# A change to a kernel

A Trainium2 kernel in Tile for eight cores. Each change is traced through the code before it is run; then its result is given, and at the end why.

## The inputs

From the reference program:

~~~python
D_MODEL = 2048
BATCH = 1
SEQ = 256
DEPTH = 1
N_META = 16
GLA_HEADS = 4
GLA_KDIM = D_MODEL // 2
GLA_VDIM = D_MODEL
GLA_DK = GLA_KDIM // GLA_HEADS
GLA_DV = GLA_VDIM // GLA_HEADS
GLA_GATE_RANK = 16
GLA_GATE_TAU = 16.0
GLA_CHUNK = 64
MLA_HEADS = D_MODEL // 128
MLA_Q_LORA = D_MODEL // 4
MLA_KV_LORA = D_MODEL // 4
MLA_NOPE = 128
MLA_ROPE = 64
MLA_QK = MLA_NOPE + MLA_ROPE
MLA_V = 128
ROPE_THETA = 10000.0
Q_BLOCK = 128
FF_HIDDEN = -(-(8 * D_MODEL) // (3 * 256)) * 256
EPS = 1e-6
IN_SPLITS = (GLA_KDIM, GLA_KDIM, GLA_VDIM, GLA_VDIM, GLA_GATE_RANK,
             MLA_Q_LORA, MLA_KV_LORA, MLA_ROPE, D_MODEL, D_MODEL)
N_IN = sum(IN_SPLITS)
kernel_name = "hybrid_gla_mla_gated_block"
_drawn_inputs = setup_float32
def setup_float32(seed: int = 0) -> dict:
    key = jax.random.key(0)
    ks = jax.random.split(key, 20)
    f32 = jnp.float32
    def nrm(k, shape, fan_in):
        return jax.random.normal(k, shape, f32) * (fan_in ** -0.5)
    def gain(k, shape):
        return 1.0 + 0.02 * jax.random.normal(k, shape, f32)
    return {
        "x": jax.random.normal(ks[0], (BATCH, SEQ, D_MODEL), f32),
        "meta_tokens": jax.random.normal(ks[1], (N_META, D_MODEL), f32),
        "norm1_g": gain(ks[2], (DEPTH, D_MODEL)),
        "w_in": nrm(ks[3], (DEPTH, D_MODEL, N_IN), D_MODEL),
        "gla_gate_w2": nrm(ks[4], (DEPTH, GLA_GATE_RANK, GLA_KDIM), GLA_GATE_RANK),
        "gla_gate_b": 0.1 * jax.random.normal(ks[5], (DEPTH, GLA_KDIM), f32),
        "gla_onorm_g": gain(ks[6], (DEPTH, GLA_DV)),
        "w_branch_a": nrm(ks[7], (DEPTH, GLA_VDIM, D_MODEL), GLA_VDIM),
        "q_a_norm_g": gain(ks[8], (DEPTH, MLA_Q_LORA)),
        "w_uq": nrm(ks[9], (DEPTH, MLA_Q_LORA, MLA_HEADS * MLA_QK), MLA_Q_LORA),
        "kv_a_norm_g": gain(ks[10], (DEPTH, MLA_KV_LORA)),
        "w_ukv": nrm(ks[11], (DEPTH, MLA_KV_LORA, MLA_HEADS * (MLA_NOPE + MLA_V)), MLA_KV_LORA),
        "q_norm_g": gain(ks[12], (DEPTH, MLA_QK)),
        "k_norm_g": gain(ks[13], (DEPTH, MLA_QK)),
        "w_branch_b": nrm(ks[14], (DEPTH, MLA_HEADS * MLA_V, D_MODEL), MLA_HEADS * MLA_V),
        "w_out": nrm(ks[15], (DEPTH, D_MODEL, D_MODEL), D_MODEL),
        "norm2_g": gain(ks[16], (DEPTH, D_MODEL)),
        "w_gate_up": nrm(ks[17], (DEPTH, D_MODEL, 2 * FF_HIDDEN), D_MODEL),
        "w_down": nrm(ks[18], (DEPTH, FF_HIDDEN, D_MODEL), FF_HIDDEN),
    }
def setup_float32(seed=0):
    import zlib
    import numpy as np
    out = dict(_drawn_inputs(seed))
    spreads = {}
    factors = {'norm1_g': 3.769,
     'gla_gate_b': 3.622,
     'gla_onorm_g': 7.954,
     'q_a_norm_g': 8.0,
     'kv_a_norm_g': 8.0,
     'q_norm_g': 8.0,
     'k_norm_g': 8.0,
     'norm2_g': 13.071}
    for name, (base, spread) in spreads.items():
        noise = np.random.default_rng([zlib.crc32(name.encode()), seed]).standard_normal(out[name].shape)
        drawn = base * np.exp(spread * noise) if base else spread * noise
        out[name] = __import__('jax').numpy.asarray(drawn.astype(out[name].dtype))
    for name, factor in factors.items():
        out[name] = (out[name] * factor).astype(out[name].dtype)
    return out
def setup_inputs():
    return {k: jnp.asarray(v).astype(jnp.bfloat16) for k, v in setup_float32(0).items()}
~~~

## The kernel

This version passes the check below.

~~~python
import numpy as np
import ml_dtypes
from concourse import mybir, bass
F32, BF, FH = mybir.dt.float32, mybir.dt.bfloat16, mybir.dt.float16
AF = mybir.ActivationFunctionType
OP = mybir.AluOpType
EPS = 1e-6
ACT_SET = "natural_log_exp_and_others"
ALL = ("core_a", "core_b", "hbm")
L, NM = 272, 16
DEPTH = 4
SILU_SET = "silu_and_others"
def input_shard_spec():
    return {
        "gla_gate_w2": (None, None, ("core_a", "core_b")),
        "gla_gate_b": (None, ("core_a", "core_b")),
        "gla_onorm_g": (None, "hbm"),
        "w_branch_a": (None, None, ALL),
        "w_uq": (None, None, ALL),
        "w_ukv": (None, None, ALL),
        "w_branch_b": (None, None, ALL),
        "w_out": (None, None, ALL),
        "norm2_g": (None, ALL),
        "w_down": (None, None, ALL),
    }
def _consts():
    bf = ml_dtypes.bfloat16
    i = np.arange(128)
    cb = np.zeros((128, 128 * 3 + 514 + 272), np.float32)
    cb[:, 0:128] = np.eye(128)
    cb[:, 128:256] = 1.0
    cb[:, 256:384] = np.where(i[None, :] <= i[:, None], 0.0, -1e30)
    s = np.arange(272)
    t = np.arange(256) + NM
    chunk = lambda p: np.where(p < NM, -1, (p - NM) // 64)
    m = ((s[:, None] <= t[None, :]) & (chunk(s)[:, None] <= chunk(t)[None, :])).astype(np.float32)
    cb[:, 384:640] = m[0:128]
    cb[:, 640:832] = m[128:256, 64:]
    cb[0:16, 832:896] = m[256:272, 192:]
    cb[0:64, 896] = 1.0
    cb[64:128, 897] = 1.0
    ch = np.zeros((128, 400), np.float32)
    ch[:, 384:400] = i[:, None] // 8 == np.arange(16)[None, :]
    ch[:, 0:128] = np.eye(128)
    for j in range(128):
        ch[j % 64, 128 + j] = 1.0
        ch[(j % 64 + 32) % 64, 256 + j] = 1.0
    cf = np.zeros((128, 2 * 272), np.float32)
    inv = 1.0 / (10000.0 ** (np.arange(0, 64, 2, dtype=np.float32) / 64))
    ang = np.arange(L, dtype=np.float32)[None, :] * inv[:, None].astype(np.float32)
    for j in range(128):
        q = j % 64
        cf[j, 0:272] = np.cos(ang[q % 32])
        cf[j, 272:544] = np.sin(ang[q % 32]) * (-1.0 if q < 32 else 1.0)
    cb[:, 898:1170] = 1.0
    cb[:, [898 + p for p in (0, 16, 80, 144, 208)]] = 0.0
    c8 = np.zeros((8, 8, 388), np.float32)
    for c in range(8):
        c8[c, c, 0] = 1.0
        c8[c, 0:4, 1] = 1.0
        c8[c, 4:8, 2] = 1.0
        c8[c, 4:8, 4:132] = 1.0
        c8[c, (c // 2) * 2:(c // 2) * 2 + 2, 132:260] = 1.0
        c8[c, :, 260:388] = 1.0
    cs = np.zeros((8, 128, 2), np.float32)
    cs[0::2] = 1 / 16
    cs[1::2] = (-1 / 16, 1.0)
    return cb.astype(bf), ch.astype(np.float16), cf, c8, cs
def kernel(tc, ins, outs):
    nc = tc.nc
    V, A, P, S, G = nc.vector, nc.scalar, nc.tensor, nc.sync, nc.gpsimd
    out = outs[0]
    cbn, chn, cfn, c8n, csn = _consts()
    cb_d, ch_d = nc.inline_tensor(cbn, name="cb_d"), nc.inline_tensor(chn, name="ch_d")
    cf_d, c8_d = nc.inline_tensor(cfn, name="cf_d"), nc.inline_tensor(c8n.reshape(64, 388), name="c8_d")
    cs_d = nc.inline_tensor(csn.reshape(1024, 2), name="cs_d")
    pid = S.partition_id()
    head = pid // 2
    with (
        tc.sbuf_pool(name="sb", bufs=1) as sb,
        tc.sbuf_pool(name="ar", bufs=1) as ar,
        tc.psum_pool(name="ps", bufs=1) as pp,
        nc.allow_non_contiguous_dma(reason="small column slices"),
        nc.allow_low_precision(reason="bf16 activations"),
        tc.manual_schedule(engines={mybir.EngineType.PE, mybir.EngineType.DVE, mybir.EngineType.Activation,
                                   mybir.EngineType.SP, mybir.EngineType.Pool}),
    ):
        def T(name, shape, dt, **kw):
            return sb.tile(shape, dt, name=name, **kw)
        KB = 1024
        base = {"x": 0, "x2": 0, "x3": 0, "w": 24 * KB, "w2": 24 * KB, "v": 44 * KB, "v2": 44 * KB,
                "j": 68 * KB, "h": 72 * KB, "g": 81 * KB, "t": 89 * KB, "t2": 89 * KB}
        pos = dict(base)
        size = {F32: 4, BF: 2, FH: 2}
        def E(reg, name, shape, dt, bufs=1):
            n = int(np.prod(shape[1:])) * size[dt]
            n = (n + 31) // 32 * 32
            t = ar.tile(shape, dt, name=name, offset=pos[reg], bufs=bufs)
            pos[reg] += n * bufs
            return t
        def PS(dt=F32, cols=512):
            return pp.tile([128, cols], dt, name="acc", tag="acc", bufs=8)
        def PT(dt):
            return pp.tile([128, 1024], dt, name="tp", tag="acc", bufs=8)
        def mm(o, l, r, start=True, stop=True):
            P.matmul(o, lhsT=l, rhs=r, start=start, stop=stop, skip_group_check=True)
        A.preload_act_table_set(ACT_SET)
        def rsq(o, i, eps, scale=1.0):
            A.activation(o, i, AF.Ln, bias=eps, scale=scale)
            A.activation(o, o, AF.Exp, scale=-0.5)
        wrm = T("wrm", [128, 512], BF)
        V.memset(wrm[:], 0.0)
        chain = []
        def ld(o, i, depth=DEPTH, after=None):
            d = S.dma_start(out=o, in_=i)
            for dep in ([chain[-depth]] if len(chain) >= depth else []) + ([after] if after else []):
                tc.add_manual_dep(d.ins, dep.name, mybir.DependencyInfo(
                    mybir.DependencyClass.Sync, mybir.DependencyReason.DATA), reason="few loads in flight")
            chain.append(d.ins)
        def ldk(w, v, nk, step=4, depth=DEPTH, after=None):
            for k in range(0, nk, step):
                ld(w[:, k:k + step, :], v[:, k:k + step, :], depth, after)
        xt = [E("x", f"x{t}", [128, 2048], BF) for t in range(2)]
        xm = E("x", "xm", [16, 2048], BF)
        xm8 = T("xm8", [128, 256], BF)
        ch = T("ch", [128, 400], FH)
        cb = T("cb", [128, 1170], BF)
        cf = T("cf", [128, 544], F32)
        c8 = T("c8", [8, 388], F32)
        cs = T("cs", [128, 2], F32)
        grow = T("grow", [32, 128], BF)
        lrow = T("lrow", [8, 128], BF)
        rrow = T("rrow", [2, 64], BF)
        A.dma_start(out=ch[:], in_=ch_d[:, :])
        S.dma_start(out=xm8[:], in_=ins["meta_tokens"][:, :].rearrange("t (c n) -> (t c) n", c=8))
        S.dma_start(out=xm[:], in_=ins["meta_tokens"][:, :])
        for t in range(2):
            for c in range(2):
                S.dma_start(out=xt[t][:, c * 1024:(c + 1) * 1024],
                            in_=ins["x"][0, t * 128:(t + 1) * 128, c * 1024:(c + 1) * 1024])
        A.dma_start(out=grow[0:16, :], in_=ins["norm1_g"][0, :].rearrange("(k p) -> k p", p=128))
        w_in, w_gu = ins["w_in"], ins["w_gate_up"]
        def load_in(reg, name, cols, off, depth=DEPTH):
            w = E(reg, name, [128, 16, cols], BF)
            ldk(w, w_in[0, :, bass.ds(off, cols)].rearrange("(k p) n -> p k n", p=128), 16, 8 if cols < 256 else 4, depth)
            return w
        wl = load_in("w", "wl", 128, pid * 128 + 6160, 4)
        S.dma_start(out=c8[:], in_=c8_d[bass.ds(pid * 8, 8), :])
        S.dma_start(out=cs[:], in_=cs_d[bass.ds(pid * 128, 128), :])
        G.dma_start(out=lrow[0:4, :], in_=ins["q_a_norm_g"][0, :].rearrange("(k p) -> k p", p=128))
        G.dma_start(out=lrow[4:8, :], in_=ins["kv_a_norm_g"][0, :].rearrange("(k p) -> k p", p=128))
        wx = E("x", "wx", [128, 16, 80], BF)
        ld(wx[:, :, 0:64], w_in[0, :, 7184:7248].rearrange("(k p) n -> p k n", p=128), 4)
        ld(wx[:, :, 64:80], w_in[0, :, 6144:6160].rearrange("(k p) n -> p k n", p=128), 4)
        ld(cb[:], cb_d[:, :], 4)
        G.dma_start(out=grow[16:18, :], in_=ins["norm2_g"][0, :].rearrange("(k p) -> k p", p=128))
        G.dma_start(out=grow[18:20, :], in_=ins["gla_gate_b"][0, :].rearrange("(k p) -> k p", p=128))
        G.dma_start(out=grow[20:22, :], in_=ins["gla_onorm_g"][0, :].rearrange("(k p) -> k p", p=128))
        G.dma_start(out=grow[22:23, :], in_=ins["q_norm_g"][0:1, 0:128])
        G.dma_start(out=grow[23:24, :], in_=ins["k_norm_g"][0:1, 0:128])
        G.dma_start(out=rrow[0:1, :], in_=ins["q_norm_g"][0:1, 128:192])
        G.dma_start(out=rrow[1:2, :], in_=ins["k_norm_g"][0:1, 128:192])
        w2 = T("w2", [128, 256], BF)
        G.dma_start(out=w2[64:80, :], in_=ins["gla_gate_w2"][0, :, :])
        wqk = load_in("w", "wqk", 256, (pid % 2) * 1024 + head * 256)
        wuq = T("wuq", [128, 4, 384], BF)
        wukv = T("wukv", [128, 4, 512], BF)
        ldk(wuq, ins["w_uq"][0, :, :].rearrange("(k p) n -> p k n", p=128), 4, 2, 3)
        ld(cf[:], cf_d[:, :], 3)
        ldk(wukv, ins["w_ukv"][0, :, :].rearrange("(k p) n -> p k n", p=128), 4, 2, 3)
        wv = load_in("w", "wv", 256, pid * 256 + 2048)
        wr = load_in("v", "wr", 256, pid * 256 + 4096)
        wza = load_in("v", "wza", 256, pid * 256 + 7248)
        wzb = load_in("v", "wzb", 256, pid * 256 + 9296)
        def load_col(name, key, after=None):
            w = T(name, [128, 16, 256], BF)
            ldk(w, ins[key][0, :, :].rearrange("(k p) n -> p k n", p=128), 16, 4, DEPTH, after)
            return w
        identb, onesb, negm = cb[:, 0:128], cb[:, 128:256], cb[:, 256:384]
        identh, pdup, pswp = ch[:, 0:128], ch[0:64, 128:256], ch[0:64, 256:384]
        cosT, sinT, rst = cf[:, 0:272], cf[:, 272:544], cb[:, 898:1170]
        onehot, sel2, selkv = c8[:, 0:1], c8[:, 1:3], c8[:, 4:132]
        selpair, sel8 = c8[:, 132:260], c8[:, 260:388]
        zg = T("zg", [128, 8, L], FH)
        lsq = T("lsq", [8, L], F32)
        qkg = E("x", "qkg", [128, 8, 2 * L], BF)
        gsq = T("gsq", [8, 256], F32)
        hsq = [T(f"hsq{t}", [8, 128], F32) for t in range(2)]
        sem = {}
        cur = []
        def open_c(recvs):
            cx = tc.collective(replica_groups=[list(range(8))], shared_outs=[r[:] for r in recvs], sems=len(recvs))
            cc = cx.__enter__()
            sem.update({id(r): q for r, q in zip(recvs, cc.sems)})
            cur[:] = [(cx, cc)]
        def close_c():
            cur[0][0].__exit__(None, None, None)
        def gather(dst, src, pat="R p f -> S p R f", key="repeat"):
            s = sem[id(dst)]
            cc = cur[0][1]
            inc = cc.remote_dma_broadcast_einops(dst[:], src, remote_sem=s, **{key: pat})
            cc.wait_inc(s, inc, acquire=[dst[:]])
        def warm(n):
            w = PS()
            for _ in range(n):
                mm(w[:], wrm[:, 0:128], wrm[:])
        open_c([zg, lsq, qkg])
        warm(8)
        gcol = T("gcol", [128, 32], F32)
        stat = T("stat", [128, 8], F32)
        junk = E("j", "junk", [128, 1024], BF)
        dg = E("j", "dg", [128, 272], F32)
        onesf = E("j", "onesf", [128, 128], F32)
        V.memset(onesf[:], 1.0)
        hT = E("h", "hT", [128, 16, L], BF)
        toks = [(xt[0], 128, 16), (xt[1], 128, 144)]
        gb4 = lambda k, m, n: gcol[:, k:k + m].unsqueeze(2).to_broadcast([128, m, n])
        def turn(t, g):
            tp = PS()
            for k in range(4):
                kk = g * 4 + k
                mm(tp[:, k * 128:(k + 1) * 128], toks[t][0][:, kk * 128:(kk + 1) * 128], identh)
            return tp
        def put(t, g, tp):
            V.tensor_tensor(hT[:, g * 4:g * 4 + 4, toks[t][2]:toks[t][2] + 128], tp[:].rearrange("p (k n) -> p k n", k=4),
                            gb4(g * 4, 4, 128), op=OP.mult)
        def squares(t, h):
            A.activation(junk[:], xt[t][:, h * 1024:(h + 1) * 1024], AF.Square,
                         accum_out=stat[:, 2 * t + h:2 * t + h + 1])
        gpid = G.partition_id()
        ghead = gpid // 2
        A.activation(junk[:, 0:256], xm8[:], AF.Square, accum_out=stat[:, 4:5])
        gp = PS()
        mm(gp[:, 0:16], grow[0:16, :], identh[0:16, 0:16])
        V.tensor_copy(gcol[:, 0:16], gp[:, 0:16])
        A.activation(dg[:, 0:16], ch[:, 384:400], AF.Copy, scale=stat[:, 4:5])
        tm = PS()
        for k in range(16):
            mm(tm[:, k * 16:(k + 1) * 16], xm[:, k * 128:(k + 1) * 128], identh[0:16, 0:16])
        V.tensor_tensor(hT[:, :, 0:16], tm[:, 0:256].rearrange("p (k n) -> p k n", k=16), gb4(0, 16, 16), op=OP.mult)
        for t in range(2):
            for h in range(2):
                ga, gb_ = turn(t, 2 * h), turn(t, 2 * h + 1)
                put(t, 2 * h, ga)
                put(t, 2 * h + 1, gb_)
                squares(t, h)
                warm(2)
        for t in range(2):
            A.activation(stat[:, 5 + t:6 + t], stat[:, 2 * t:2 * t + 1], AF.Identity,
                         bias=stat[:, 2 * t + 1:2 * t + 2])
            A.activation(dg[:, 16 + 128 * t:144 + 128 * t], identh, AF.Copy, scale=stat[:, 5 + t:6 + t])
        lrowf = T("lrowf", [8, 128], F32)
        V.tensor_copy(lrowf[:], lrow[:])
        def proj(w, c0, m, n0=0, mid={}):
            ps = PS()
            for k in range(16):
                if k in mid:
                    mid[k]()
                mm(ps[:m, 0:L - n0], w[:, k, c0:c0 + m], hT[:, k, n0:L], k == 0, k == 15)
            return ps
        Bc = T("Bc", [128, L], F32)
        B2 = T("B2", [1, L], F32)
        def scale_row():
            bp = PS()
            mm(bp[:, 0:L], onesf[:], dg[:])
            rsq(Bc[:], bp[:, 0:L], EPS, 1 / 2048)
            V.tensor_tensor(B2[:], Bc[0:1, :], Bc[0:1, :], op=OP.mult)
        lgc = T("lgc", [128, 1], F32)
        def lat_gain():
            lg = PS()
            mm(lg[:, 0:1], lrowf[:], onehot)
            V.tensor_copy(lgc[:], lg[:, 0:1])
        def lat_mid():
            scale_row()
            lat_gain()
        ps = proj(wl, 0, 128, mid={11: lat_mid})
        zl = E("t", "zl", [128, L], FH)
        zsq = E("t", "zsq", [128, L], BF)
        V.scalar_tensor_tensor(zl[:], ps[:, 0:L], lgc[:], Bc[:], op0=OP.mult, op1=OP.mult)
        A.activation(zsq[:], ps[:, 0:L], AF.Square)
        gather(zg, zl[:])
        rgh = T("rgh", [64, 2], FH)
        gq, gbv, g2c = gcol[:, 22:23], gcol[:, 18:20], gcol[:, 16:18]
        s192, s512 = 192 ** 0.5, 512 ** 0.5
        gsc = T("gsc", [128, 4], F32)
        def gains():
            gt = PS()
            mm(gt[:, 0:24], grow[0:24, :], identh[0:24, 0:24])
            V.tensor_copy(gcol[:, 16:24], gt[:, 16:24])
            gr = PS()
            mm(gr[0:64, 0:2], rrow[:, :], identh[0:2, 0:2])
            V.tensor_copy(rgh[:], gr[0:64, 0:2])
            V.tensor_scalar(gsc[:, 0:1], gcol[:, 23:24], s192, None, op0=OP.mult)
            V.tensor_scalar(gsc[:, 1:3], gcol[:, 20:22], s512, None, op0=OP.mult)
        zs = T("zs", [1, L], F32)
        def lat_squares():
            sp = PS()
            mm(sp[0:1, 0:L], onesb[:, 0:1], zsq[:])
            V.tensor_tensor(zs[:], sp[0:1, 0:L], B2[:], op=OP.mult)
            gather(lsq, zs[:], "R p f -> S (R p) f")
        xp = proj(wx, 0, 80, mid={8: lat_squares, 12: gains})
        kl = E("t", "kl", [80, L], FH)
        V.tensor_tensor(kl[:], xp[0:80, 0:L], Bc[0:80, :], op=OP.mult)
        krq = E("t", "krq", [64, L], BF)
        A.activation(krq[:], kl[0:64, :], AF.Square)
        rgc = T("rgc", [128, 4], F32)
        def rope_gains():
            rg = PS()
            mm(rg[:, 0:2], pdup, rgh[:])
            mm(rg[:, 2:4], pswp, rgh[:])
            V.tensor_copy(rgc[:, 0:4:2], rg[:, 0:4:2])
            V.tensor_scalar(rgc[:, 1:4:2], rg[:, 1:4:2], s192, None, op0=OP.mult)
        wrs = T("wrs", [128, 4, 2, 2, 64], BF)
        uqv = wuq[:].rearrange("p k (h d) -> p k h d", h=2)
        pos["u"] = pos["t"]
        b = E("t", "b", [128, 2, L], F32)
        mn = E("t", "mn", [128, 2, L], F32)
        ln = E("t", "ln", [128, 2, L], F32)
        def gate_logits():
            for a in range(2):
                lgt = PS()
                mm(lgt[:, 0:L], w2[64:80, a * 128:(a + 1) * 128], kl[64:80, :])
                A.activation(ln[:, a, :], lgt[:, 0:L], AF.Abs, bias=gbv[:, a:a + 1])
                V.tensor_scalar(mn[:, a, :], lgt[:, 0:L], gbv[:, a:a + 1], 0.0, op0=OP.add, op1=OP.min)
                A.activation(ln[:, a, :], ln[:, a, :], AF.Exp, scale=-1.0)
                A.activation(ln[:, a, :], ln[:, a, :], AF.Ln, bias=1.0)
        qp = [proj(wqk, 0, 128, mid={8: rope_gains, 3: gate_logits})]
        kd_p, ks_p = PS(), PS()
        mm(kd_p[:, 0:L], pdup, kl[0:64, :])
        mm(ks_p[:, 0:L], pswp, kl[0:64, :])
        eb = E("t", "eb", [128, 2, L], F32)
        ec = T("ec", [128, 2, 4], F32)
        qk = E("t", "qk", [128, 2, L], BF)
        krot, krt = E("t", "krot", [128, L], F32), E("t", "krt", [128, L], F32)
        for a in range(2):
            V.tensor_tensor(mn[:, a, :], mn[:, a, :], ln[:, a, :], op=OP.subtract)
            V.tensor_tensor_scan(b[:, a, :], rst, mn[:, a, :], 0.0, op0=OP.mult, op1=OP.add)
            A.activation(eb[:, a, :], b[:, a, :], AF.Exp, scale=cs[:, 0:1])
            G.tensor_tensor(eb[:, a, :], eb[:, a, :], Bc[:], op=OP.mult)
        for h in range(2):
            V.tensor_copy(wrs[:, :, 0, h], uqv[:, :, h, 128:192])
            V.tensor_copy(wrs[:, :, 1, h, 0:32], uqv[:, :, h, 160:192])
            V.tensor_copy(wrs[:, :, 1, h, 32:64], uqv[:, :, h, 128:160])
        rcx = E("t", "rcx", [128, L], F32)
        tt = []
        def lat_norm():
            rcp = PS()
            mm(rcp[:, 0:L], selkv, lsq[:])
            t_ = PS()
            for j in range(2):
                mm(t_[:, 2 * j:2 * j + 2], lsq[:, 16 + 128 * j:144 + 128 * j], sel2)
            tt.append(t_)
            rsq(rcx[:], rcp[:, 0:L], EPS, 1 / 512)
        qp.append(proj(wqk, 128, 128, mid={8: lat_norm}))
        tt = tt[0]
        for a in range(2):
            V.scalar_tensor_tensor(qk[:, a, :], qp[a][:, 0:L], cs[:, 1:2], eb[:, a, :], op0=OP.mult, op1=OP.mult)
        zgn = E("t", "zgn", [128, 4, L], FH)
        for k in (0, 2):
            V.tensor_tensor(zgn[:, k:k + 2, :], zg[:, 4 + k:6 + k, :],
                            rcx[:].unsqueeze(1).to_broadcast([128, 2, L]), op=OP.mult)
        gather(qkg, qk[:].rearrange("p a f -> p (a f)"))
        A.activation(ec[:], b[:, :, 15:208:64], AF.Exp, scale=1 / 16)
        blk = [(0, 128), (128, 128), (256, 16)]
        eq = T("eq", [128, 2], F32)
        for t in range(2):
            V.tensor_scalar(eq[:, t:t + 1], tt[:, 2 * t:2 * t + 1], 192 * EPS / 512, 192 * EPS * EPS,
                            op0=OP.mult, op1=OP.add)
        skn = E("t", "skn", [128, 2, L], BF)
        khn = E("t", "khn", [128, 2, L], FH)
        khr = E("t", "khr", [128, L], FH)
        fr = E("t", "fr", [128, 2, L], F32)
        qn = E("t", "qn", [128, 2, 256], FH)
        sqn = E("t", "sqn", [128, 2, 256], BF)
        sqr = E("t", "sqr", [128, 256], BF)
        qrt = E("t", "qrt", [128, 2, 256], F32)
        qro = E("t", "qro", [128, 256], FH)
        vm = E("t", "vm", [128, 3, 256], BF)
        vT = E("t", "vT", [128, 2, L], BF)
        vt = E("t", "vt", [128, 3, 256], BF)
        kps = []
        def kup(h):
            kp = PS()
            kps.append(kp)
            for k in range(4):
                mm(kp[:, 0:L], wukv[:, k, h * 256:h * 256 + 128], zgn[:, k, :], k == 0, k == 3)
            A.activation(skn[:, h, :], kp[:, 0:L], AF.Square)
        def kfac(h):
            s2 = PS()
            mm(s2[:, 0:L], onesb[0:64, :], krq[:], True, False)
            mm(s2[:, 0:L], onesb, skn[:, h, :], False, True)
            rsq(fr[:, h, :], s2[:, 0:L], 192 * EPS)
        def kfin(h):
            V.scalar_tensor_tensor(khn[:, h, :], kps[h][:, 0:L], gsc[:, 0:1], fr[:, h, :], op0=OP.mult, op1=OP.mult)
            hs = slice(64 * h, 64 * h + 64)
            V.tensor_tensor(khr[hs, :], krot[hs, :], fr[hs, h, :], op=OP.mult)
        def qup(h):
            ps = PS()
            for k in range(4):
                mm(ps[:, 0:256], wuq[:, k, h * 192:h * 192 + 128], zg[:, k, 16:], k == 0, k == 3)
            A.activation(sqn[:, h, :], ps[:, 0:256], AF.Square)
            A.activation(qn[:, h, :], ps[:, 0:256], AF.Copy, scale=gq)
        def qrope(u):
            ps = PS()
            for k in range(4):
                mm(ps[:, 0:256], wrs[:, k, u].rearrange("p h d -> p (h d)"), zg[:, k, 16:], k == 0, k == 3)
            if u == 0:
                A.activation(sqr[:], ps[:, 0:256], AF.Square)
            V.scalar_tensor_tensor(qrt[:, u, :], ps[:, 0:256], rgc[:, 2 * u:2 * u + 1], (cosT, sinT)[u][:, 16:],
                                   op0=OP.mult, op1=OP.mult)
        qup(0)
        qup(1)
        qrope(0)
        qrope(1)
        V.scalar_tensor_tensor(krot[:], kd_p[:, 0:L], rgc[:, 1:2], cosT, op0=OP.mult, op1=OP.mult)
        V.scalar_tensor_tensor(krt[:], ks_p[:, 0:L], rgc[:, 3:4], sinT, op0=OP.mult, op1=OP.mult)
        G.tensor_tensor(krot[:], krot[:], krt[:], op=OP.add)
        V.tensor_tensor(qro[:], qrt[:, 0, :], qrt[:, 1, :], op=OP.add)
        kup(0)
        kup(1)
        kfac(0)
        kfac(1)
        kfin(0)
        qs_p = PS()
        for t in range(2):
            for h in range(2):
                o = qs_p[:, 2 * t + h:2 * t + h + 1]
                mm(o, sqn[:, h, t * 128:(t + 1) * 128], onesb[:, 0:1], True, False)
                mm(o, sqr[:, t * 128:(t + 1) * 128], cb[:, 896 + h:897 + h], False, True)
        kfin(1)
        rq = T("rq", [128, 4], F32)
        for t in range(2):
            rsq(rq[:, 2 * t:2 * t + 2], qs_p[:, 2 * t:2 * t + 2], eq[:, t:t + 1])
        kvv = wukv[:].rearrange("p k (h d) -> p k h d", h=2)
        for j, (s0, n) in enumerate(blk):
            ps = PS()
            for k in range(4):
                mm(ps[:n, 0:256].rearrange("p (h d) -> p h d", h=2), zgn[:, k, s0:s0 + n], kvv[:, k, :, 128:256],
                   k == 0, k == 3)
            A.activation(vm[:n, j, :], ps[:n, 0:256], AF.Copy)
        close_c()
        loc = E("u", "loc", [128, 2, 2, L], BF)
        G.dma_start(out=loc[:].rearrange("p q a f -> p q (a f)"), in_=qkg[:, bass.ds(ghead * 2, 2), :])
        oag = E("x2", "oag", [128, 8, 512], BF)
        obg = E("x2", "obg", [128, 8, 512], BF)
        mg = [E("x2", f"mg{t}", [128, 8, 256], BF) for t in range(2)]
        hgg = [E("g", f"hgg{t}", [128, 8, 256], BF) for t in range(2)]
        open_c([gsq, oag, obg, *mg, *hgg, *hsq])
        wba = load_col("wba", "w_branch_a")
        wbb = load_col("wbb", "w_branch_b")
        xs = T("xs", [128, 2, 256], BF)
        ld(xs[:], ins["x"][0, :, bass.ds(pid * 256, 256)].rearrange("(t p) n -> p t n", p=128))
        wo = load_col("wo", "w_out")
        kks = [E("u", f"kk{i}", [128, 2, L], BF) for i in range(4)]
        st8 = T("st8", [128, 4, 4], F32)
        pns, pes = [], []
        def scores(t, h):
            nk = 144 + 128 * t
            u = 2 * t + h
            hs = slice(64 * h, 64 * h + 64)
            ts_ = slice(t * 128, (t + 1) * 128)
            sc = PS()
            mm(sc[:, 0:nk], qn[:, h, ts_], khn[:, h, 0:nk], True, False)
            mm(sc[:, 0:nk], qro[hs, ts_], khr[hs, 0:nk], False, False)
            mm(sc[:, nk - 128:nk], identb, negm, False, True)
            V.reduce_max(st8[:, u, 0:1], sc[:, 0:nk], axis=mybir.AxisListType.X)
            V.tensor_scalar(st8[:, u, 1:2], st8[:, u, 0:1], rq[:, u:u + 1], -1.0, op0=OP.mult, op1=OP.mult)
            pe = sb.tile([128, L], F32, name="pe", bufs=2)
            A.activation(pe[:, 0:nk], sc[:, 0:nk], AF.Exp, bias=st8[:, u, 1:2], scale=rq[:, u:u + 1],
                         accum_out=st8[:, u, 2:3])
            pes.append(pe)
        def weights(t, h):
            nk = 144 + 128 * t
            u = 2 * t + h
            pn = E("t", f"pn{u}", [128, L], BF)
            V.reciprocal(st8[:, u, 3:4], st8[:, u, 2:3])
            V.tensor_scalar(pn[:, 0:nk], pes[u][:, 0:nk], st8[:, u, 3:4], None, op0=OP.mult)
            pns.append(pn)
        def attend(t, h):
            nk = 144 + 128 * t
            u = 2 * t + h
            kb = [b_ for b_ in ((0, 128), (128, 16 if t == 0 else 128), (256, 16)) if b_[0] < nk]
            tp = PT(BF)
            pT = sb.tile([128, 3, 128], BF, name="pT", bufs=4)
            for j, (s0, n) in enumerate(kb):
                P.transpose(tp[:n, j * 128:(j + 1) * 128], pns[u][:, s0:s0 + n], identb)
            A.activation(pT[:, 0:1 + t, :], tp[:, 0:128 * (1 + t)].rearrange("p (j f) -> p j f", f=128), AF.Copy)
            A.activation(pT[0:16, 1 + t, :], tp[0:16, 128 * (1 + t):128 * (2 + t)], AF.Copy)
            return pT, kb
        def pv(t, h, pT, kb):
            for j, (s0, n) in enumerate(kb):
                mm(ob_p[:, h * 256 + t * 128:h * 256 + (t + 1) * 128], vm[:n, j, h * 128:(h + 1) * 128],
                   pT[:n, j, :], j == 0, j == len(kb) - 1)
        def vproj(a):
            ps = proj(wv, a * 128, 128)
            V.tensor_tensor(vT[:, a, :], ps[:, 0:L], Bc[:], op=OP.mult)
        scores(0, 0)
        scores(0, 1)
        weights(0, 0)
        scores(1, 0)
        weights(0, 1)
        scores(1, 1)
        weights(1, 0)
        weights(1, 1)
        vproj(0)
        prev = loc[:, 1]
        for i in range(4):
            st, en = 16 + 64 * i, (128, 256, 256, 272)[i]
            for a in range(2):
                V.tensor_scalar(kks[i][:, a, 0:st], prev[:, a, 0:st], ec[:, a, i:i + 1], None, op0=OP.mult)
            V.tensor_copy(kks[i][:, :, st:en], loc[:, 1, :, st:en])
            prev = kks[i]
        vproj(1)
        a0 = attend(0, 0)
        a1 = attend(0, 1)
        sr = T("sr", [128, 2, 256], BF)
        rth = E("t", "rth", [128, 2, 256], F32)
        rr = E("t", "rr", [128, 2, 256], F32)
        og = E("t", "og", [128, 2, 256], F32)
        rps = {}
        def rproj(a):
            rps[a] = proj(wr, a * 128, 128, 16)
        def rgate(a, mid=None):
            ps = rps[a]
            V.tensor_tensor(rr[:, a, :], ps[:, 0:256], Bc[:, 16:], op=OP.mult)
            A.activation(rth[:, a, :], rr[:, a, :], AF.Exp, scale=-1.0)
            if mid:
                mid()
            V.tensor_scalar(rth[:, a, :], rth[:, a, :], 1e19, None, op0=OP.min)
            A.activation(rth[:, a, :], rth[:, a, :], AF.Ln, bias=1.0)
            A.activation(rth[:, a, :], rth[:, a, :], AF.Exp, scale=-1.0)
            V.tensor_tensor(sr[:, a, :], rr[:, a, :], rth[:, a, :], op=OP.mult)
        sg = T("sg", [128, 2, 2, 256], F32)
        def zproj(u, a):
            ps = proj((wza, wzb)[u], a * 128, 128, 16)
            V.tensor_tensor(sg[:, u, a, :], ps[:, 0:256], Bc[:, 16:], op=OP.mult)
            A.activation(sg[:, u, a, :], sg[:, u, a, :], AF.Exp, scale=-1.0)
            V.tensor_scalar(sg[:, u, a, :], sg[:, u, a, :], 1e19, None, op0=OP.min)
            A.activation(sg[:, u, a, :], sg[:, u, a, :], AF.Ln, bias=1.0)
            A.activation(sg[:, u, a, :], sg[:, u, a, :], AF.Exp, scale=-1.0)
        for j, (s0, n) in enumerate(blk):
            tp = PT(BF)
            for a in range(2):
                P.transpose(tp[:n, a * 128:(a + 1) * 128], vT[:, a, s0:s0 + n], identb)
            A.activation(vt[:n, j, :], tp[:n, 0:256], AF.Copy)
        am = [E("u", "am0", [128, 256], BF), E("u", "am1", [128, 192], BF), E("u", "am2", [16, 64], BF)]
        mks = [cb[:, 384:640], cb[:, 640:832], cb[0:16, 832:896]]
        for j, (s0, n) in enumerate(blk):
            ps = PS()
            for i in range(j and j if j < 2 else 3, 4):
                c0 = (i - (0, 1, 3)[j]) * 64
                for a in range(2):
                    mm(ps[:n, c0:c0 + 64], kks[i][:, a, s0:s0 + n],
                       loc[:, 0, a, 16 + i * 64:16 + (i + 1) * 64], a == 0, a == 1)
            w = (256, 192, 64)[j]
            V.tensor_tensor(am[j][:], ps[:n, 0:w], mks[j], op=OP.mult)
        rproj(0)
        op_ = PS()
        for a in range(2):
            for j, (s0, n) in enumerate(blk):
                t0 = (0, 64, 192)[j]
                mm(op_[:, a * 256 + t0:(a + 1) * 256], vt[:n, j, a * 128:(a + 1) * 128], am[j][:], j == 0, j == 2)
        osq = E("t", "osq", [128, 512], BF)
        A.activation(osq[:], op_[:], AF.Square)
        ob_p = PS()
        pv(0, 0, *a0)
        pv(0, 1, *a1)
        sp = PS()
        for a in range(2):
            mm(sp[0:1, 0:256], onesb[:, 0:1], osq[:, a * 256:(a + 1) * 256], a == 0, a == 1)
        gs = T("gs", [1, 256], F32)
        gsi = V.tensor_copy(gs[:], sp[0:1, 0:256])
        gather(gsq, gs[:], "R p f -> S (R p) f")
        rgate(0)
        a0 = attend(1, 0)
        a1 = attend(1, 1)
        rproj(1)
        pv(1, 0, *a0)
        pv(1, 1, *a1)
        ob = E("t", "ob", [128, 512], BF)
        rgate(1, lambda: V.tensor_copy(ob[:], ob_p[:]))
        gather(obg, ob[:])
        for a in range(2):
            V.scalar_tensor_tensor(og[:, a, :], op_[:, a * 256:(a + 1) * 256], gsc[:, 1 + a:2 + a], sr[:, a, :],
                                   op0=OP.mult, op1=OP.mult)
        rp = PS()
        mm(rp[:, 0:256], selpair, gsq[:])
        rb = E("t", "rb", [128, 256], F32)
        rsq(rb[:], rp[:, 0:256], 512 * EPS)
        oa = E("t", "oa", [128, 2, 256], BF)
        for a in range(2):
            oai = V.tensor_tensor(oa[:, a, :], og[:, a, :], rb[:], op=OP.mult)
        gather(oag, oa[:].rearrange("p a f -> p (a f)"))
        gv = w_gu[0, :, :].rearrange("(k p) n -> p k n", p=128)
        wg1 = E("w2", "wg1", [128, 16, 512], BF)
        ldk(wg1[:, :, 0:256], gv[:, :, bass.ds(pid * 704, 256)], 16, 4, 3, oai.ins)
        ldk(wg1[:, :, 256:512], gv[:, :, bass.ds(pid * 704 + 5632, 256)], 16, 4, 3, oai.ins)
        zproj(0, 0)
        zproj(0, 1)
        zproj(1, 0)
        zproj(1, 1)
        wg2 = E("v2", "wg2", [128, 16, 896], BF)
        gu3 = gv[:, :, bass.ds(pid * 704 + 5632 + 256, 384)]
        gu4 = gv[:, :, bass.ds(pid * 704 + 5632 + 640, 64)]
        gg4 = gv[:, :, bass.ds(pid * 704 + 256, 448)]
        ldk(wg2[:, 0:10, 0:448], gg4[:, 0:10, :], 10, 2, 3)
        v3 = lambda ap: ap.rearrange("p (a f) -> p a f", a=2)
        m1 = E("t2", "m1", [128, 2, 256], F32)
        m2 = [E("t2", f"m2{t}", [128, 2, 128], F32) for t in range(2)]
        mt = [E("t2", f"mt{t}", [128, 256], BF) for t in range(2)]
        hg = [E("t2", f"hg{t}", [128, 256], BF) for t in range(2)]
        hq = [E("t2", f"hq{t}", [128, 256], BF) for t in range(2)]
        hb = T("hb", [128, 2, 2, 128], BF)
        for t in range(2):
            ts_ = slice(t * 128, (t + 1) * 128)
            ya = PS()
            for a in range(2):
                for k in range(16):
                    c0 = (k % 2) * 256 + t * 128
                    mm(ya[:, a * 128:(a + 1) * 128], wba[:, k, a * 128:(a + 1) * 128], oag[:, k // 2, c0:c0 + 128],
                       k == 0, k == 15)
            V.tensor_tensor(m1[:, :, ts_], v3(ya[:, 0:256]), sg[:, 0, :, ts_], op=OP.mult)
            yb = PS()
            for a in range(2):
                for k in range(16):
                    c0 = (k % 2) * 256 + t * 128
                    mm(yb[:, a * 128:(a + 1) * 128], wbb[:, k, a * 128:(a + 1) * 128], obg[:, k // 2, c0:c0 + 128],
                       k == 0, k == 15)
            V.tensor_tensor(m2[t][:], v3(yb[:, 0:256]), sg[:, 1, :, ts_], op=OP.mult)
            mti = V.tensor_tensor(v3(mt[t][:]), m1[:, :, ts_], m2[t][:], op=OP.add)
            gather(mg[t], mt[t][:])
        for t in range(2):
            ps = PS()
            for a in range(2):
                o = ps[:, a * 128:(a + 1) * 128]
                mm(o, xs[:, t, a * 128:(a + 1) * 128], identb, True, False)
                for k in range(16):
                    mm(o, wo[:, k, a * 128:(a + 1) * 128], mg[t][:, k // 2, (k % 2) * 128:(k % 2 + 1) * 128],
                       False, k == 15)
            hgi = V.tensor_tensor(v3(hg[t][:]), v3(ps[:, 0:256]), g2c.unsqueeze(2).to_broadcast([128, 2, 128]), op=OP.mult)
            gather(hgg[t], hg[t][:])
            A.activation(hq[t][:], ps[:, 0:256], AF.Square)
            hbi = A.activation(hb[:, :, t, :], v3(ps[:, 0:256]), AF.Copy)
            if t == 0:
                ldk(wg2[:, 10:16, 0:448], gg4[:, 10:16, :], 6, 2, 3, hbi.ins)
                for c in (0, 8):
                    ld(wg2[:, c:c + 8, 448:512], gu4[:, c:c + 8, :], 3)
            else:
                ldk(wg2[:, :, 512:896], gu3, 16, 2, 3)
        def hsum(t):
            sp = PS()
            for a in range(2):
                mm(sp[0:1, 0:128], onesb[:, 0:1], hq[t][:, a * 128:(a + 1) * 128], a == 0, a == 1)
            hs1 = sb.tile([1, 128], F32, name="hs1", bufs=2)
            V.tensor_copy(hs1[:], sp[0:1, 0:128])
            gather(hsq[t], hs1[:], "R p f -> S (R p) f")
        hsum(0)
        hsum(1)
        wd = E("t2", "wd", [128, 5, 8, 256], BF)
        wdm = E("t2", "wdm", [64, 8, 256], BF)
        wdv = ins["w_down"][0, :, :].rearrange("(r q) n -> r q n", r=8)
        for i in (0, 1, "m", 2, 3, 4):
            o, r0, n = (wdm, 640, 64) if i == "m" else (wd[:, i], i * 128, 128)
            for c in (0, 4):
                ld(o[:, c:c + 4, :], wdv[c:c + 4, r0:r0 + n, :].rearrange("r p n -> p r n"), 3)
        close_c()
        ag01 = [E("x3", f"ag01{t}", [128, 8, 256], BF) for t in range(2)]
        agm = E("x3", "agm", [64, 8, 256], BF)
        ag = {i: E("x3", f"ag{i}", [128, 8, 256], BF) for i in (2, 3, 4)}
        fo = [E("t2", f"fo{t}", [128, 8, 256], BF) for t in range(2)]
        rh = E("t2", "rh", [128, 256], F32)
        gs_l = [E("t2", f"gs_{q}", [128, 256], F32) for q in range(2)]
        us_l = [E("t2", f"us_{q}", [128, 256], F32) for q in range(2)]
        si_l = [E("t2", f"si_{q}", [128, 256], F32) for q in range(2)]
        act01 = [E("t2", f"act01{q}", [128, 256], BF) for q in range(2)]
        actm = E("t2", "actm", [64, 256], BF)
        act = {i: E("t2", f"act{i}", [128, 256], BF) for i in (2, 3, 4)}
        fin = [E("t2", f"fin{q}", [128, 256], BF) for q in range(2)]
        open_c([*ag01, agm, *ag.values(), *fo])
        def norm2(t):
            rp = PS()
            mm(rp[:, 0:128], sel8, hsq[t][:])
            o = rh[:, t * 128:(t + 1) * 128]
            rsq(o, rp[:, 0:128], EPS, 1 / 2048)
        def glu(q, gps, ups, r, dst, n):
            p = dst.shape[0]
            g_, u_, s_ = gs_l[q][:p, 0:n], us_l[q][:p, 0:n], si_l[q][:p, 0:n]
            V.tensor_tensor(g_, gps, r[:p], op=OP.mult)
            A.activation(s_, g_, AF.Silu)
            V.tensor_tensor(u_, ups, r[:p], op=OP.mult)
            V.tensor_tensor(dst, u_, s_, op=OP.mult)
        def up(w, c0, o, t):
            for k in range(16):
                mm(o, w[:, k, c0:c0 + 128], hgg[t][:, k // 2, (k % 2) * 128:(k % 2 + 1) * 128], k == 0, k == 15)
        cnt = 0
        g1 = []
        for t in range(2):
            for i in range(2):
                ps = PS()
                up(wg1, i * 128, ps[:, 0:128], t)
                up(wg1, 256 + i * 128, ps[:, 128:256], t)
                g1.append(ps)
            norm2(t)
        A.preload_act_table_set(SILU_SET)
        for t in range(2):
            for i in range(2):
                ps = g1[2 * t + i]
                glu(cnt % 2, ps[:, 0:128], ps[:, 128:256], rh[:, t * 128:(t + 1) * 128],
                    act01[t][:, i * 128:(i + 1) * 128], 128)
                cnt += 1
            gather(ag01[t], act01[t][:])
        ps = PS()
        for t in range(2):
            up(wg2, 384, ps[:, t * 128:(t + 1) * 128], t)
        glu(cnt % 2, ps[0:64, 0:256], ps[64:128, 0:256], rh[:], actm[:], 256)
        cnt += 1
        gather(agm, actm[:])
        for i in (2, 3, 4):
            ps = PS()
            for t in range(2):
                up(wg2, (i - 2) * 128, ps[:, t * 128:(t + 1) * 128], t)
            for t in range(2):
                up(wg2, 512 + (i - 2) * 128, ps[:, 256 + t * 128:256 + (t + 1) * 128], t)
            glu(cnt % 2, ps[:, 0:256], ps[:, 256:512], rh[:], act[i][:], 256)
            cnt += 1
            gather(ag[i], act[i][:])
        da = [PS(), PS()]
        for t in range(2):
            for a in range(2):
                mm(da[t][:, a * 128:(a + 1) * 128], hb[:, a, t, :], identb, a == 0, False)
        def down(t, i, last=False):
            for r in range(8):
                if i == "m":
                    l, w = agm[:, r, t * 128:(t + 1) * 128], wdm[:, r, :]
                elif i < 2:
                    l, w = ag01[t][:, r, i * 128:(i + 1) * 128], wd[:, i, r, :]
                else:
                    l, w = ag[i][:, r, t * 128:(t + 1) * 128], wd[:, i, r, :]
                mm(da[t][:, 0:256], l, w, False, last and r == 7)
        for i in (0, 1):
            for t in range(2):
                down(t, i)
        for i in ("m", 2):
            for t in range(2):
                down(t, i)
        for t in range(2):
            down(t, 3)
            down(t, 4, True)
            V.tensor_copy(fin[t][:], da[t][:, 0:256])
            gather(fo[t], fin[t][:])
            S.dma_start(out=out[0, t * 128:(t + 1) * 128, :], in_=fo[t][:].rearrange("p r n -> p (r n)"))
        close_c()
~~~

## The check

Each version is built for the chip and then run in the instruction-level simulator with its race detector on. The run must end, and the outputs must be finite and agree with the reference within bounds. A version can fail by a data race, a semaphore race, a deadlock, NaN or inf, wrong values, a read of memory that it has not written, or a refusal by the build. The simulator fills memory that was never written with NaN and refuses most reads of bytes that still belong to an earlier tile. Tile gives a tile its slot at its first write; tiles of one tag take their slots in the order in which the code first writes them, while other ready work may be reordered; a deadlock over slots is found when the kernel is built.

## Change 1, to the kernel above

~~~diff
--- before.py
+++ after.py
@@ -88,7 +88,7 @@
         def T(name, shape, dt, **kw):
             return sb.tile(shape, dt, name=name, **kw)
         KB = 1024
-        base = {"x": 0, "x2": 0, "x3": 0, "w": 24 * KB, "w2": 24 * KB, "v": 44 * KB, "v2": 44 * KB,
+        base = {"x": 0, "x2": 0, "x3": 0, "w": 24 * KB, "w2": 24 * KB, "v": 44 * KB, "v0": 44 * KB, "v2": 44 * KB,
                 "j": 68 * KB, "h": 72 * KB, "g": 81 * KB, "t": 89 * KB, "t2": 89 * KB}
         pos = dict(base)
         size = {F32: 4, BF: 2, FH: 2}
@@ -140,6 +140,16 @@
                             in_=ins["x"][0, t * 128:(t + 1) * 128, c * 1024:(c + 1) * 1024])
         A.dma_start(out=grow[0:16, :], in_=ins["norm1_g"][0, :].rearrange("(k p) -> k p", p=128))
         w_in, w_gu = ins["w_in"], ins["w_gate_up"]
+        xs = T("xs", [128, 2, 256], BF)
+        xms = E("x", "xms", [16, 256], BF)
+        wx = E("x", "wx", [128, 2, 80], BF)
+        gor = T("gor", [2, 128], BF)
+        own = bass.ds(pid * 256, 256)
+        S.dma_start(out=xs[:], in_=ins["x"][0, :, own].rearrange("(t p) n -> p t n", p=128))
+        S.dma_start(out=xms[:], in_=ins["meta_tokens"][:, own])
+        S.dma_start(out=gor[:, :], in_=ins["norm1_g"][0, own].rearrange("(k p) -> k p", p=128))
+        S.dma_start(out=wx[:, :, 0:64], in_=w_in[0, own, 7184:7248].rearrange("(k p) n -> p k n", p=128))
+        S.dma_start(out=wx[:, :, 64:80], in_=w_in[0, own, 6144:6160].rearrange("(k p) n -> p k n", p=128))
         def load_in(reg, name, cols, off, depth=DEPTH):
             w = E(reg, name, [128, 16, cols], BF)
             ldk(w, w_in[0, :, bass.ds(off, cols)].rearrange("(k p) n -> p k n", p=128), 16, 8 if cols < 256 else 4, depth)
@@ -149,10 +159,7 @@
         S.dma_start(out=cs[:], in_=cs_d[bass.ds(pid * 128, 128), :])
         G.dma_start(out=lrow[0:4, :], in_=ins["q_a_norm_g"][0, :].rearrange("(k p) -> k p", p=128))
         G.dma_start(out=lrow[4:8, :], in_=ins["kv_a_norm_g"][0, :].rearrange("(k p) -> k p", p=128))
-        wx = E("x", "wx", [128, 16, 80], BF)
-        ld(wx[:, :, 0:64], w_in[0, :, 7184:7248].rearrange("(k p) n -> p k n", p=128), 4)
-        ld(wx[:, :, 64:80], w_in[0, :, 6144:6160].rearrange("(k p) n -> p k n", p=128), 4)
-        ld(cb[:], cb_d[:, :], 4)
+        ld(cb[:, 0:256], cb_d[:, 0:256], 4)
         G.dma_start(out=grow[16:18, :], in_=ins["norm2_g"][0, :].rearrange("(k p) -> k p", p=128))
         G.dma_start(out=grow[18:20, :], in_=ins["gla_gate_b"][0, :].rearrange("(k p) -> k p", p=128))
         G.dma_start(out=grow[20:22, :], in_=ins["gla_onorm_g"][0, :].rearrange("(k p) -> k p", p=128))
@@ -163,15 +170,13 @@
         w2 = T("w2", [128, 256], BF)
         G.dma_start(out=w2[64:80, :], in_=ins["gla_gate_w2"][0, :, :])
         wqk = load_in("w", "wqk", 256, (pid % 2) * 1024 + head * 256)
+        ld(cb[:, 256:1170], cb_d[:, 256:1170])
         wuq = T("wuq", [128, 4, 384], BF)
         wukv = T("wukv", [128, 4, 512], BF)
         ldk(wuq, ins["w_uq"][0, :, :].rearrange("(k p) n -> p k n", p=128), 4, 2, 3)
         ld(cf[:], cf_d[:, :], 3)
         ldk(wukv, ins["w_ukv"][0, :, :].rearrange("(k p) n -> p k n", p=128), 4, 2, 3)
         wv = load_in("w", "wv", 256, pid * 256 + 2048)
-        wr = load_in("v", "wr", 256, pid * 256 + 4096)
-        wza = load_in("v", "wza", 256, pid * 256 + 7248)
-        wzb = load_in("v", "wzb", 256, pid * 256 + 9296)
         def load_col(name, key, after=None):
             w = T(name, [128, 16, 256], BF)
             ldk(w, ins[key][0, :, :].rearrange("(k p) n -> p k n", p=128), 16, 4, DEPTH, after)
@@ -183,6 +188,7 @@
         selpair, sel8 = c8[:, 132:260], c8[:, 260:388]
         zg = T("zg", [128, 8, L], FH)
         lsq = T("lsq", [8, L], F32)
+        xg = E("v0", "xg", [80, 8, L], BF)
         qkg = E("x", "qkg", [128, 8, 2 * L], BF)
         gsq = T("gsq", [8, 256], F32)
         hsq = [T(f"hsq{t}", [8, 128], F32) for t in range(2)]
@@ -204,7 +210,7 @@
             w = PS()
             for _ in range(n):
                 mm(w[:], wrm[:, 0:128], wrm[:])
-        open_c([zg, lsq, qkg])
+        open_c([xg, zg, lsq, qkg])
         warm(8)
         gcol = T("gcol", [128, 32], F32)
         stat = T("stat", [128, 8], F32)
@@ -245,6 +251,24 @@
                 put(t, 2 * h + 1, gb_)
                 squares(t, h)
                 warm(2)
+        go = PS()
+        mm(go[:, 0:2], gor[:, :], identh[0:2, 0:2])
+        gown = T("gown", [128, 2], F32)
+        V.tensor_copy(gown[:], go[:, 0:2])
+        hTo = E("t", "hTo", [128, 2, L], BF)
+        for c in range(2):
+            cs_ = slice(c * 128, (c + 1) * 128)
+            to = PS()
+            mm(to[:, 0:16], xms[:, cs_], identh[0:16, 0:16])
+            for t in range(2):
+                mm(to[:, 16 + 128 * t:144 + 128 * t], xs[:, t, cs_], identh)
+            A.activation(hTo[:, c, :], to[:, 0:L], AF.Copy, scale=gown[:, c:c + 1])
+        xo = PS()
+        for c in range(2):
+            mm(xo[:80, 0:L], wx[:, c, :], hTo[:, c, :], c == 0, c == 1)
+        xp_ = E("t", "xpart", [80, L], BF)
+        A.activation(xp_[:], xo[:80, 0:L], AF.Copy)
+        gather(xg, xp_[:])
         for t in range(2):
             A.activation(stat[:, 5 + t:6 + t], stat[:, 2 * t:2 * t + 1], AF.Identity,
                          bias=stat[:, 2 * t + 1:2 * t + 2])
@@ -264,19 +288,16 @@
             bp = PS()
             mm(bp[:, 0:L], onesf[:], dg[:])
             rsq(Bc[:], bp[:, 0:L], EPS, 1 / 2048)
-            V.tensor_tensor(B2[:], Bc[0:1, :], Bc[0:1, :], op=OP.mult)
         lgc = T("lgc", [128, 1], F32)
         def lat_gain():
             lg = PS()
             mm(lg[:, 0:1], lrowf[:], onehot)
             V.tensor_copy(lgc[:], lg[:, 0:1])
-        def lat_mid():
-            scale_row()
-            lat_gain()
-        ps = proj(wl, 0, 128, mid={11: lat_mid})
+        ps = proj(wl, 0, 128, mid={4: lat_gain, 11: scale_row})
         zl = E("t", "zl", [128, L], FH)
         zsq = E("t", "zsq", [128, L], BF)
         V.scalar_tensor_tensor(zl[:], ps[:, 0:L], lgc[:], Bc[:], op0=OP.mult, op1=OP.mult)
+        V.tensor_tensor(B2[:], Bc[0:1, :], Bc[0:1, :], op=OP.mult)
         A.activation(zsq[:], ps[:, 0:L], AF.Square)
         gather(zg, zl[:])
         rgh = T("rgh", [64, 2], FH)
@@ -298,11 +319,6 @@
             mm(sp[0:1, 0:L], onesb[:, 0:1], zsq[:])
             V.tensor_tensor(zs[:], sp[0:1, 0:L], B2[:], op=OP.mult)
             gather(lsq, zs[:], "R p f -> S (R p) f")
-        xp = proj(wx, 0, 80, mid={8: lat_squares, 12: gains})
-        kl = E("t", "kl", [80, L], FH)
-        V.tensor_tensor(kl[:], xp[0:80, 0:L], Bc[0:80, :], op=OP.mult)
-        krq = E("t", "krq", [64, L], BF)
-        A.activation(krq[:], kl[0:64, :], AF.Square)
         rgc = T("rgc", [128, 4], F32)
         def rope_gains():
             rg = PS()
@@ -324,7 +340,18 @@
                 V.tensor_scalar(mn[:, a, :], lgt[:, 0:L], gbv[:, a:a + 1], 0.0, op0=OP.add, op1=OP.min)
                 A.activation(ln[:, a, :], ln[:, a, :], AF.Exp, scale=-1.0)
                 A.activation(ln[:, a, :], ln[:, a, :], AF.Ln, bias=1.0)
-        qp = [proj(wqk, 0, 128, mid={8: rope_gains, 3: gate_logits})]
+        kl = E("t", "kl", [80, L], FH)
+        krq = E("t", "krq", [64, L], BF)
+        def rope_key():
+            xp = PS()
+            for r in range(8):
+                mm(xp[:80, 0:L], identb[0:80, 0:80], xg[:, r, :], r == 0, r == 7)
+            V.tensor_tensor(kl[:], xp[0:80, 0:L], Bc[0:80, :], op=OP.mult)
+            A.activation(krq[:], kl[0:64, :], AF.Square)
+        qp = [proj(wqk, 0, 128, mid={5: rope_key, 7: lat_squares, 9: gains, 11: rope_gains, 13: gate_logits})]
+        wr = load_in("v", "wr", 256, pid * 256 + 4096)
+        wza = load_in("v", "wza", 256, pid * 256 + 7248)
+        wzb = load_in("v", "wzb", 256, pid * 256 + 9296)
         kd_p, ks_p = PS(), PS()
         mm(kd_p[:, 0:L], pdup, kl[0:64, :])
         mm(ks_p[:, 0:L], pswp, kl[0:64, :])
@@ -448,8 +475,6 @@
         open_c([gsq, oag, obg, *mg, *hgg, *hsq])
         wba = load_col("wba", "w_branch_a")
         wbb = load_col("wbb", "w_branch_b")
-        xs = T("xs", [128, 2, 256], BF)
-        ld(xs[:], ins["x"][0, :, bass.ds(pid * 256, 256)].rearrange("(t p) n -> p t n", p=128))
         wo = load_col("wo", "w_out")
         kks = [E("u", f"kk{i}", [128, 2, L], BF) for i in range(4)]
         st8 = T("st8", [128, 4, 4], F32)
~~~

### Trace

1. The hunks, in order.
 - `base`: new region `"v0"` at 44 KB, the same start as `"v"`.
 - Early loads: `xs` moved up; `xms`, `wx` now [128,2,80], `gor`, all on `S`, offset `own = bass.ds(pid*256,256)`.
 - Full `wx` loads removed; `cb` load split at column 256.
 - `wr`, `wza`, `wzb` loads moved from before `load_col` to after the first `proj(wqk...)`.
 - `xg` [80,8,272] BF in `v0`, added to the first `open_c`.
 - New block: `go`, `gown`, `hTo`, `to`, `xo`, `xpart`, `gather(xg, ...)`.
 - `lat_mid` split into mids 4 and 11; the `B2` product moves after `zl`.
 - `proj(wx)` removed; `rope_key` added; mids of the first `wqk` projection are 5, 7, 9, 11, 13.
 - Old `xs` load removed.

2. Does the partial product equal the removed one? The old `proj(wx,0,80)` summed 16 blocks of 128 channels. Core r now holds channels 256r to 256r+255. For c=0: `mm(to[:, 0:16], xms[:, cs_], identh[0:16, 0:16])` gives [128,16], then t=0 fills columns 16:144 and t=1 144:272. `gown[:, c]` is row c of `gor` turned, that is norm1_g at 256r+128c+p, matching hTo channels. `wx[:, c, :]` holds w_in rows 256r+128c+p. Two matmuls accumulate into `xo[:80]`. Over r=0..7 this covers all 2048 channels, once each. The partials are rounded to bf16, about 0.2 percent each, and summed in fp32. `Bc` is applied afterwards as before. The values agree.

3. PSUM flags: three `start=True` matmuls share the bank of `to`. The Trainium skill on PSUM says first_mm clears bits, not data; nothing accumulates into those columns afterwards, so the data stays. `xo` and `xp` each hold one group. No bank has two open groups.

4. Operand legality. `hTo` is written by ACT from PSUM with a [128,1] fp32 scale, as `dg` is. `xms`, `gor` and `identb[0:80,0:80]` start at partition 0. bf16 against `identh` is the mix `turn` uses. `identb` and `onesb` lie in `cb[:, 0:256]`, loaded first; masks, `negm` and `rst` lie in the second load, tracked on the same tile.

5. Who writes each name before its first read? `gor`, `xs`, `xms`, `wx` come from plain `S` DMAs issued before the `wl` loads. `xs` is in `sb` with its own tag, so it stays valid until the `wo` step. In the first `wqk` projection: k=5 writes `kl`, `krq` from `xg` and `Bc` (written in the `wl` projection); k=7 uses `zsq`, `B2`; k=9 writes `gcol[:,16:24]`, `rgh`; k=11 reads `rgh`; k=13 reads `gbv` and `kl`. Each reader follows its writer. `lat_norm` in the second projection follows the `lsq` gather at k=7.

6. Does the `t`/`u` shift make aliases wrong? Before `pos["u"]`: hTo 1088, xpart 544, zl 544, zsq 544, so u starts at 2720. From there b, mn, ln fill 6528, then kl and krq 1088. `loc` (2176) lies on b, the four kk (4352) on mn and ln, the am tiles (512+384+128=1024) on kl and krq. `krq` is last read in `kfac`, `kl` in the `kd_p`, `ks_p` matmuls, `b` in `ec`; all precede those writes in the code, and the tile dependencies carry the order.

7. Region `x`: 12288 + 512 + 320 + 8704 = 21824, under 24576. `obg` at 8..16 KB still lies on qkg, whose last read is the `loc` copy before the second `open_c`. No new problem.

8. Space. `t` ends at 44000+1632 = 45632, under `t2` at 51200, so the arena still ends at 91136+51200 = 142336. The `sb` tiles: constants, rows and wrm to `w2` 9632; wuq, wukv 7168; three column weights 24576; zg, lsq, gsq, hsq 7488; gcol to lgc 2880; rgh, gsc, zs, rgc, wrs 3232; ec, eq, rq, xs, st8 1184; pe, pT 5248; sr, sg, gs, hb, hs1 8192. That is 69600; gor 256 and gown 32 make 69888. Total 212224 against about 212,800 (224 minus 16 KiB and small reserves): about 600 left. It fits, though narrowly; small builder constants would have to exceed that remainder.

9. Does `wr` overwrite `xg` too early? `xg` covers 45056..49408 and `wr` 45056..53248. The gather's `cc.wait_inc(s, inc, acquire=[dst[:]])` stands before the PE reads at k=5, `mm(xp[:80, 0:L], identb[0:80, 0:80], xg[:, r, :], ...)`, r=0..7. `load_in("v", "wr", ...)` comes after these in the code, so its first write takes the bytes after xg's readers. The wait covers all eight senders, so no peer's write remains in flight to those bytes. Before `xg` nothing occupied the region. This was the reason for moving the loads; had `wr` stayed ahead, the order would have reversed.

10. Can the collective still hold `xg` when `wr` is written? `close_c()` comes later, and the list of shared outputs includes `xg`. Whether leaving the collective touches its shared outputs is not printed. No passing region is reused inside an open collective, so the code offers no precedent. The printed lines show no access to `xg` after `rope_key`.

11. Cycles? PE waits at k=5 for `xg`, which needs the `xo` matmuls of every core, earlier on each PE queue. The `wr` load waits on that PE read, and nothing needed for the `xg` exchange is loaded after it: wuq, wukv, wv, wqk all precede it on `S`. PSUM tiles inside the first `wqk` projection are ps, xp, sp, gt, gr, rg, lgt twice; every one but ps is consumed by its own mid, so the eight slots turn over.

12. Semaphores: the first collective asks for four, the second already asks for nine (gsq, oag, obg, two mg, two hgg, two hsq). `xg` has its own entry in `sem`, so no wait mixes increments. An 80-partition source uses the pattern `agm` uses with 64.

13. Weighing: values, producers and aliases agree. The riskiest access is the `wr` load over `xg`, closed by the acquire wait plus the PE readers placed before `load_in("v", "wr", ...)`; the residue is the unseen end of the collective and the roughly 600 bytes left. The forecast is a pass.

Verdict before the run: it passes the check (chance of passing: 77 in 100).

### Result

The version passed the check.

## Why change 1 passed

A near version deadlocked:

~~~text
concourse.bass_interp.DeadlockException: Deadlock detected!
Tile xg_191 (needed by I-197, InstRemoteDMABroadcastHostgenTriggerAnt from kernel.py::202) is waiting for a slot of tag 'offset=45056 bytes=4352 bufs=1 align_bytes=32' of pool 'ar' (bufs=1); live tiles on the bytes of that tag's free slots: wr_174.
If tiles on the same bytes must be live at the same time, give one of them other bytes, for example with offset= or a larger ring window.
Core 0, ins I-198, InstRegisterAlu from kernel.py::202 deadlocked waiting for instruction I-197, InstRemoteDMABroadcastHostgenTriggerAnt from kernel.py::202 to start in instruction I-198
[cut]
~~~

From that version to this one:

~~~diff
--- before.py
+++ after.py
@@ -178,7 +178,4 @@
         ldk(wukv, ins["w_ukv"][0, :, :].rearrange("(k p) n -> p k n", p=128), 4, 2, 3)
         wv = load_in("w", "wv", 256, pid * 256 + 2048)
-        wr = load_in("v", "wr", 256, pid * 256 + 4096)
-        wza = load_in("v", "wza", 256, pid * 256 + 7248)
-        wzb = load_in("v", "wzb", 256, pid * 256 + 9296)
         def load_col(name, key, after=None):
             w = T(name, [128, 16, 256], BF)
@@ -353,4 +350,7 @@
             A.activation(krq[:], kl[0:64, :], AF.Square)
         qp = [proj(wqk, 0, 128, mid={5: rope_key, 7: lat_squares, 9: gains, 11: rope_gains, 13: gate_logits})]
+        wr = load_in("v", "wr", 256, pid * 256 + 4096)
+        wza = load_in("v", "wza", 256, pid * 256 + 7248)
+        wzb = load_in("v", "wzb", 256, pid * 256 + 9296)
         kd_p, ks_p = PS(), PS()
         mm(kd_p[:, 0:L], pdup, kl[0:64, :])
~~~

The easiest break is the reuse of the bytes at 44 KB: `xg` covers 45056 to 49408 and `wr` 45056 to 53248. By the check's rule a tile gets its slot at its first write, so code order decides which of the two is live first.

Here `open_c([xg, zg, lsq, qkg])` and `gather(xg, xp_[:])` both come before the `wr` load, so `xg` is live first. `rope_key`, run as mid 5 of the first `wqk` projection, holds its only reads: `mm(xp[:80, 0:L], identb[0:80, 0:80], xg[:, r, :], r == 0, r == 7)`. `cc.wait_inc(s, inc, acquire=[dst[:]])` makes those reads wait for the full count; it holds no engine. Only then comes `wr = load_in("v", "wr", 256, pid * 256 + 4096)`, so `xg` can be released before `wr` needs its slot.

The near version kept the three loads after `wv`. `wr` was then written first and lived until `rproj`, which the code places after `rope_key`. The message reports that state: `xg_191` waits for the slot at offset 45056, and the live tile is `wr_174`. The broadcast I-197, made where `open_c` opens the collective, cannot start, nor can `gather(xg, xp_[:])` behind it on Pool, so `rope_key` lacks its input, and `rproj`, which `tc.manual_schedule` keeps behind it on PE, never frees `wr`. The last link is read from the code; the message names the slot, its holder, I-197 and I-198.

On a chip. No chip run of this version is shown, and a pass in the simulator leaves that open.

The trace in hindsight. The forecast was right. Step 9 decided it, with the overlap and both orders; step 11 added that nothing the `xg` exchange needs is loaded behind `wr`.

Step 10 is false in "No passing region is reused inside an open collective": `wg1` in `w2` lies over `wl`, `wqk` and part of `wv`, inside the second collective. What is new is reuse of a shared output's bytes before its own collective is closed.

Step 4 is false in "from PSUM with a [128,1] fp32 scale, as `dg` is": `dg` is made from `ch` in SBUF; `qn` is the PSUM case.

Step 8's sums recount to 212224, about 600 under the limit of about 212,800. The pass settles that remainder for the build, and step 10's doubt for the checker.

To carry over. When a gathered buffer shares a fixed offset with a weight tile, check which is first written in code order, and that no use of the first must wait for the second's first write. If the tile written first can be read only behind the other's readers, as here where `tc.manual_schedule` keeps PE in the order written, the slot deadlocks at build.
